# A change to a kernel

A Trainium2 kernel in raw Bass. Each change is traced through the code before it is run; then its result is given, and at the end why.

## The inputs

From the reference program:

~~~python
D_MODEL = 1024
BATCH = 1
SEQ = 256
DEPTH = 2
N_A_LAYERS = DEPTH // 2
N_B_LAYERS = DEPTH - N_A_LAYERS
POOL_WINDOWS = (2, 4, 8, 16)
N_POOL_GROUPS = len(POOL_WINDOWS)
POOL_GROUP = D_MODEL // N_POOL_GROUPS
HEAD_DIM = 64
N_HEADS = D_MODEL // HEAD_DIM
MOBA_BLOCK = 256
MOBA_TOPK = 3
Q_BLOCK = 128
NUM_BUCKETS = 32
MAX_DISTANCE = 128
D_FF = -(-8 * D_MODEL // (3 * 256)) * 256
EPS = 1e-6
DEPTH_2 = 1
F32 = jnp.float32
RMS_EPS = 1e-6
N_ATTN_HEADS = 8
ATTN_HEAD_DIM = 64
ATTN_W = N_ATTN_HEADS * ATTN_HEAD_DIM
IDX_HEADS = 16
IDX_DIM = 32
IDX_Q = IDX_HEADS * IDX_DIM
TOPK_MAX = 256
Q_BLOCK_2 = 64
N_BUCKETS = 32
RWKV_HEADS = 8
RWKV_HEAD = 64
RWKV_W = RWKV_HEADS * RWKV_HEAD
DECAY_LORA = 64
ICLR_LORA = 64
GATE_LORA = 128
RWKV_IN = 3 * RWKV_W + DECAY_LORA + ICLR_LORA + GATE_LORA
GN_EPS = 64e-5
RWKV_START = 3 * ATTN_W + IDX_Q + IDX_DIM + IDX_HEADS
N_IN = RWKV_START + RWKV_IN + 2 * D_MODEL
N_EXPERTS = 64
N_GROUPS = 8
TOPK_GROUPS = 4
MOE_TOPK = 8
def setup_inputs(seed=0):
    out = dict(first_inputs(seed))
    for name, value in second_inputs(seed + 1).items():
        if name != "x":
            out[name + "_2"] = value
    return out
def setup_inputs(seed=0):
    import zlib
    import numpy as np
    out = dict(_drawn_inputs(seed))
    spreads = {}
    factors = {'norm1_g_2': 2.681,
     'k_k_2': 47.576,
     'k_a_2': 4.667,
     'lnx_g_2': 30.829,
     'lnx_b_2': 23.595,
     'final_g_2': 7.565,
     'norm2_g_2': 4.289}
    for name, (base, spread) in spreads.items():
        noise = np.random.default_rng([zlib.crc32(name.encode()), seed]).standard_normal(out[name].shape)
        drawn = base * np.exp(spread * noise) if base else spread * noise
        out[name] = jnp.asarray(drawn.astype(out[name].dtype))
    for name, factor in factors.items():
        out[name] = (out[name] * factor).astype(out[name].dtype)
    return out
~~~

## The kernel

This version passes the check below. Parts that the changes do not touch are left out, as marked.

~~~python
import math
from contextlib import ExitStack
import numpy as np
import concourse.bass as bass
from concourse import mybir
F32 = mybir.dt.float32
BF16 = mybir.dt.bfloat16
F32R = mybir.dt.float32r
I32 = mybir.dt.int32
ALU = mybir.AluOpType
ACT = mybir.ActivationFunctionType
AX_XYZ = mybir.AxisListType.XYZ
AX_X = mybir.AxisListType.X
P = 128
T = 256
# ... lines 16 to 20 left out
HEADS_1, HEADS_2, HEAD = 16, 8, 64
ATTN_W = HEADS_2 * HEAD
# ... lines 23 to 33 left out
SHIFTS = 32
# ... lines 35 to 76 left out
N_VEC = _n
# ... lines 78 to 87 left out
def constants():
    c = np.zeros((P, N_CONST), np.float32)
# ... lines 90 to 105 left out
    put("slots", np.broadcast_to(np.arange(CAP) - NOT_CHOSEN, (P, CAP)))
# ... lines 107 to 109 left out
def bias_selector():
# ... lines 111 to 115 left out
    m = np.zeros((BUCKETS + 1, 2 * T), np.float32)
# ... lines 117 to 119 left out
def pool_inverse_counts():
    t = np.arange(T)
    rows = [1.0 / np.minimum(t + 1, w).astype(np.float32) for w in WINDOWS]
    return np.broadcast_to(np.stack(rows).astype(np.float32)[None], (P, 4, T)).copy()
def build(nc, xT, vec, consts, selector, inv_count, pool_w, ws, ada, rel, lora, router, router_bias, experts, final_row, out):
    bias_line = nc.dram_tensor("bias_line", (HEADS_1 + HEADS_2, SHIFTS, 2 * T), F32, kind="Internal").ap()
    gate_row = nc.dram_tensor("gate_row", (1, D), F32, kind="Internal").ap()
    dense_rows = nc.dram_tensor("dense_rows", (EXPERTS, T), F32, kind="Internal").ap()
    with ExitStack() as ctx:
# ... lines 129 to 135 left out
        scr = sb("scr", [P, 14600])
        x = sb("x", [P, KC, T])
        vecs = sb("vecs", [P, N_VEC])
        con = sb("con", [P, N_CONST])
        ones = sb("ones", [P, P])
        zeros = sb("zeros", [P, 512], BF16)
        rt = sb("rt", [P, T])
        rinv = sb("rinv", [P, T])
        small = sb("small", [P, 72])
# ... lines 145 to 147 left out
        relw = sb("relw", [BUCKETS + 1, HEADS_1 + HEADS_2])
        banks = ctx.enter_context(nc.psum_tensor("banks", [P, 8, 512], F32))
        B = [banks[:, i, :] for i in range(8)]
# ... lines 151 to 162 left out
        def vcol(name, c):
            return vecs[:, VEC[name][0] + c:VEC[name][0] + c + 1]
# ... lines 165 to 168 left out
        eps, gn_eps, eps_squared = small[:, 0:1], small[:, 1:2], small[:, 36:37]
# ... lines 170 to 185 left out
        nmax, rsum, rrec1, rrec2 = (small[:, lo:lo + 8].rearrange("p (b h s) -> p b h s", b=2, h=2) for lo in (2, 10, 40, 20))
        v1, bias1 = view(8448, TB, D), view(10496, HEADS_1, T)
# ... lines 188 to 197 left out
        csil, csig = small[:, 64:72], small[:, 28:36]
        line_sb, sel_sb = view(13952, 2 * T), view(0, 2 * T)
        both_norms, squared = view(9984, KC, P), small[:, 40:48]
# ... lines 201 to 216 left out
        bias2, mask2 = spare(4608, HEADS_2, T), spare(11776, 384)
# ... lines 218 to 228 left out
        gn_root, gn_inverse, gn_rows = small[:, 2:18], small[:, 20:36], view(2048, 2 * AC * TB, HEAD)
        inv_t, xm = view(6432, NCH * AC, CH), view(7456, NCH * AC, CH)
        gst, rhs_u, u_sb = view(8480, 2, AC, CH), view(8992, AC, CH), view(9248, AC, CH)
        keep = small[:, 20:34]
        power, power_before, chunk_mask = view(6432, AC, T), view(7456, AC, T), rinv[:]
        p_end = small[:, 40:56].rearrange("p (a b) -> p a b", a=AC)
# ... lines 235 to 251 left out
        beyond, flag = small[:, 58:59], small[:, 59:60].bitcast(I32)
# ... lines 253 to 265 left out
        slot_gate = [small[:, 56 + q:57 + q] for q in range(2)]
# ... lines 267 to 276 left out
        sum_floor = small[:, 48:50]
# ... lines 278 to 280 left out
        sums, root, inverse = small[:, 40:44].rearrange("p (a b) -> p a b", a=TB), small[:, 44:46], small[:, 46:48]
        landed = [sem(f"weights_landed{i}") for i in range(RING)]
        w_used = sem("weights_used")
        x_loaded, vec_loaded, const_loaded, sel_loaded, pool_loaded = (sem(s) for s in ("x_loaded", "vec_loaded", "const_loaded", "sel_loaded", "pool_loaded"))
        sq_ready, ss_ready, rt_ready, h_ready, x_ready = (sem(s) for s in ("sq_ready", "ss_ready", "rt_ready", "h_ready", "x_ready"))
        ones_ready, pe_step, line_copied, line_stored, bias_loaded = (sem(s) for s in ("ones_ready", "pe_step", "line_copied", "line_stored", "bias_loaded"))
# ... lines 287 to 327 left out
        dve_step, act_step = sem("dve_step"), sem("act_step")
# ... lines 329 to 350 left out
        def by_bank(a):
            return a.rearrange("p (a b) t -> p a b t", a=2)
        def by_parity(a):
            return a.rearrange("p (x i) t -> p i x t", i=2)
        def tile_masks(name, lo=0, n=NCH * AC):
            a = CONST[name][0] + lo
            return con[:, a:a + CH].unsqueeze(1).broadcast_to([P, n, CH])
        H_BASE = {2: 8, 5: 24, 6: 32}
        SQ_BASE = {0: 0, 1: 4, 2: 8, 3: 12, 4: 16, 6: 20, 7: 24}
        X_BASE = {1: 0, 2: 4, 3: 8, 4: 12, 6: 16, 7: 20}
        H_PARTS = {1: 0, 3: 4 * KC}
        KV_PARTS, HQ_PARTS, O1_PARTS, IN_PARTS = KC, 2 * KC, 3 * KC, 5 * KC
        O2_PARTS, RW_PARTS, MIXED_PARTS = 6 * KC, 6 * KC + AC, 7 * KC
        MOD_BANKS = (B[7], B[4], B[7], B[4], B[3])
        def mod_lanes(g):
            return MOD_BANKS[g][:, 0:3 * LANES * len(MOD_GROUPS[g])]
        PROJ_BANKS = [B[5], B[7], B[4]]
        U_V1, U_K1 = 0, 8
        U_Z = 24
        def proj_bank(u):
            return B[5 + u % 2] if u < U_Z else PROJ_BANKS[u % 3]
        BR_GROUP = 48
        W_IW, W_IK, W_ZR, W_V, W_Q, W_GATE = 0, 5, 6, 20, 24, 32
        def win_hi_of(i):
            if W_V <= i < W_Q:
                return v2_cols[:, (i - W_V) * TILE:(i - W_V + 1) * TILE]
            return (win_hi if i < W_Q else win_late)[i % 4]
        def win_lo_of(i):
            if W_V <= i < W_Q:
                return v2_lo_cols[:, (i - W_V) * TILE:(i - W_V + 1) * TILE]
            place, cols = win_tile(i)
            return slot_lo[place][:, cols]
        def win_tile(i):
            return PLACE[S_WIN + i // 3], slice(i % 3 * TILE, (i % 3 + 1) * TILE)
        IW_AT, IDX_AT, LO_AT, LORA_AT, DECAY_AT, KK_AT, KK_SQRT_AT, EXP_AT, BONUS_AT = 3, (8, 11, 14, 17), 16, 18, 20, 30, 31, 32, 35
        V_PAIRS = KC // 2
        KQ_TILES = 2 * KC
        WO_ORDER = (0, 2, 1, 3, 5, 4, 6, 7)
        def wo_part(dc):
            return V_PAIRS + KQ_TILES + WO_ORDER.index(dc)
        def wo_slot(dc):
            return PLACE[S_O + dc // 3], slice(dc % 3 * TILE, (dc % 3 + 1) * TILE)
        def load_toeplitz(eng, dst, first, heads, signal):
            for a in range(P // SHIFTS):
                start = first * SHIFTS * 2 * T + P - 1 - SHIFTS * a
                src = bass.AP(bias_line.tensor, start, [[2 * T - 1, SHIFTS], [SHIFTS * 2 * T, heads], [1, T]])
# ... lines 397 to 406 stand in the diff
            def load_ada(a):
                p = ADA_PLACE[a]
                sp.dma_start(ring[:, p * SLOT:(p + 1) * SLOT], ada[a]).then_inc(landed[p], 16)
# ... lines 410 to 422 stand in the diff
            def tile_done(n):
                return U_K1 + n + 1
            for n in range(1, 7):
                load(n)
            for n in range(7, RING):
                load_after(n, ada_used, n - 6)
            for n in range(RING, S_KVQ + 4):
                load_after(n, w_used, n - RING + 1)
            for a in (*MOD_GROUPS[1], *MOD_GROUPS[2]):
                sp.wait_ge(w_used, S_KVQ - RING + ADA_PLACE[a] + 1)
                load_ada(a)
            for a, n in zip((*MOD_GROUPS[1], *MOD_GROUPS[2]), (*range(S_KVQ + 4, S_KVQ + 8), S_O, S_O + 1)):
                load_after(n, ada_used, a + 1)
            load(S_O + 2)
            for n in range(5):
                load_after(S_FFN2 + n, proj_ready, tile_done(3 + 3 * n))
            load(S_FFN2 + 5)
            load_after(S_FFN2 + 6, s_ready, HEADS_1 // 2)
            for n in range(S_FFN2 + 7, N_SLOTS):
                if n == S_WIN + 10:
                    sp.wait_ge(w_used, S_WIN + 4)
                    sp.dma_start(loraw, lora).then_inc(bias2_lora_loaded, 16)
                    load_toeplitz(sp, bias2, HEADS_1, HEADS_2, bias2_lora_loaded)
                    sp.wait_ge(mod_ready, 5)
                    with nc.allow_non_contiguous_dma(reason="one column a chunk"):
                        sp.dma_start(gate_row.rearrange("a (c p) -> p (a c)", p=P), mod[:, 40:48]).then_inc(rows_loaded, 16)
                if n == S_WIN + 3:
                    for a in (*MOD_GROUPS[3], *MOD_GROUPS[4]):
                        sp.wait_ge(w_used, S_FFN2 + RING + FROM_THREE.index(ADA_PLACE[a]) + 1)
                        load_ada(a)
                if S_WIN + 3 <= n < S_WIN + 10 and PLACE[n] in ADA_PLACE[10:]:
                    load_after(n, ada_used, 11 + ADA_PLACE[10:].index(PLACE[n]))
                else:
                    load_after(n, w_used, TENANT[n] + 1 if n >= S_FFN2 + RING else S_FFN2)
            def load_gate_up(u, e):
                sp.dma_start(unit(u)[:, 0:GATE_UP], experts[e, :, 0:GATE_UP]).then_inc(gu_landed[u], 16)
            def load_down(u, e):
                sp.dma_start(unit(u)[:, GATE_UP:], experts[e, :, GATE_UP:]).then_inc(down_landed[u], 16)
            for u, (done, count) in enumerate(((y_ready, NCH), (br_ready, 3), (res_ready, 4 + 2), (res_ready, 4 + KC))):
                if u == 1:
                    sp.wait_ge(rw_ready, 1)
                if u == 2:
                    sp.wait_ge(res_ready, 4 + 3)
                    sp.dma_start(SHARED_UNIT, experts[0]).then_inc(shared_landed, 16)
                sp.wait_ge(done, count)
                load_gate_up(u, 1 + u)
# ... lines 469 to 496 left out
        def _(pool):
            pool.wait_ge(line_stored, 16)
            pool.wait_ge(proj_ready, U_K1)
            load_toeplitz(pool, bias1, 0, HEADS_1, bias_loaded)
# ... lines 501 to 552 left out
        def _(pe):
            def wait_slot(n):
                pe.wait_ge(landed[PLACE[n]], 16 * LOADS[n])
            def norm_sum(k, bank=B[6], weights=lambda c: ones[:]):
                for g in range(4):
                    pe.wait_ge(sq_ready, SQ_BASE[k] + g + 1)
                    for c in (2 * g, 2 * g + 1):
                        mm = nc.tensor.matmul(bank[:, 0:T], weights(c), sq[:, c, :], start=(c == 0), stop=(c == KC - 1))
                mm.then_inc(ss_ready, 1)
            def clear_y():
                for b in range(4):
                    nc.tensor.matmul(B[b], zeros[:, 0:P], zeros[:], start=True, stop=False, skip_group_check=True)
# ... lines 565 to 569 left out
            def down(w, a):
                for tb in range(TB):
                    for half in range(2):
                        mm = nc.tensor.matmul(B[2 * tb + half], a[:, tb * P:(tb + 1) * P], w(half), start=False, stop=False, skip_group_check=True)
                return mm
            def three(out, hi, lo, move_hi, move_lo, start, stop):
                nc.tensor.matmul(out, hi, move_hi, start=start, stop=False, skip_group_check=True)
                nc.tensor.matmul(out, hi, move_lo, start=False, stop=False, skip_group_check=True)
                return nc.tensor.matmul(out, lo, move_hi, start=False, stop=stop, skip_group_check=True)
# ... lines 579 to 597 left out
                            for c in range(KC):
                                part = slice(c * P, (c + 1) * P)
                                mm = three(B[c // 2][:, c % 2 * T:c % 2 * T + T], w[:, part], lo[:, part], act_hi[a], act_lo[a], False, False)
                            mm.then_inc(w_used, 1)
            def tile_w(base, i):
                return slot(base + i // 3)[:, i % 3 * TILE:(i % 3 + 1) * TILE]
            def attention_steps(n0, q_of, k_of, v, ex, pts, o_banks, o_free):
                def rows(p):
                    return slice(p * HEAD, (p + 1) * HEAD)
                def scores(j):
                    if n0 + j:
                        pe.wait_ge(s_used, n0 + j)
                    for p in range(2):
                        nc.tensor.matmul(B[p][:, 0:T], q_of(j)[rows(p), P:T], k_of(j)[rows(p), :], start=True, stop=True)
                    for p in range(2):
                        mm = nc.tensor.matmul(B[p][:, T:T + P], q_of(j)[rows(p), 0:P], k_of(j)[rows(p), 0:P], start=True, stop=True)
                    mm.then_inc(s_ready, 1)
                def turn(a):
                    pe.wait_ge(p_ready, n0 + a + 1)
                    for p in range(2):
                        for d, s in ((0, T), (P, 0), (2 * P, P)):
                            mm = nc.tensor.transpose(B[2 + p][:, d:d + P], ex[a % len(ex)][:, p, s:s + P], ident)
                    mm.then_inc(pt_ready, 1)
                def values(a):
                    b = o_banks[a % len(o_banks)]
                    pe.wait_ge(pts_ready, n0 + a + 1)
                    if a >= len(o_banks):
                        o_free(a - len(o_banks) + 1)
                    head = [slice((2 * a + p) * HEAD, (2 * a + p + 1) * HEAD) for p in range(2)]
                    for p in range(2):
                        nc.tensor.matmul(b[rows(p), 0:T], v[:, 0, head[p]], pts[:, p, 0:T], start=True, stop=False, skip_group_check=True)
                    for p in range(2):
                        mm = nc.tensor.matmul(b[rows(p), P:T], v[:, 1, head[p]], pts[:, p, T:T + P], start=False, stop=True, skip_group_check=True)
                    mm.then_inc(o_ready, 1)
                return scores, turn, values
            def modulation(g, c0, c1):
                slots = MOD_GROUPS[g]
                n = LANES * 3 * len(slots)
                chunk = 4 * n
                lo = ADA_PLACE[slots[0]] * SLOT
                for c in range(c0, c1):
                    first, last = c * chunk // SLOT, ((c + 1) * chunk - 1) // SLOT
                    for a in slots[first:last + 1]:
                        pe.wait_ge(landed[ADA_PLACE[a]], 16 * ADA_LOADS[a])
                    for r in range(4):
                        mm = nc.tensor.matmul(mod_lanes(g)[LANES * r:LANES * (r + 1), :], csil[:, c:c + 1].broadcast_to([P, LANES]), ring[:, lo + c * chunk + r * n:lo + c * chunk + (r + 1) * n],
# ... lines 644 to 653 stand in the diff
            pe.wait_ge(pool_loaded, 32)
            for g in range(4):
                pe.wait_ge(pool_d, g + 1)
                for e in range(2):
                    for c in range(2):
                        mm = nc.tensor.matmul(B[g][:, e * T:(e + 1) * T], poolw[:, g, c, e * P:(e + 1) * P], h[:, 2 * g + c, :], start=(c == 0), stop=(c == 1))
                mm.then_inc(pool_y, 1)
            modulation(0, 6, KC)
            norm_sum(1)
            ffn(S_FFN1, 1, 0)
            modulation(1, 0, 3)
            norm_sum(2)
            modulation(1, 3, KC)
            pe.wait_ge(mod_ready, 1)
            modulation(2, 0, KC)
            def proj_three(u, stationary, moving, ready=None, n=T):
                bank = proj_bank(u)
                if u >= U_Z:
                    pe.wait_ge(proj_used, u - 2)
                elif u >= 2:
                    pe.wait_ge(proj_used, u - 1)
                for c in range(KC):
                    if ready is not None:
                        pe.wait_ge(h_lo_ready, ready + c + 1)
                    mm = three(bank[:, 0:n], *stationary(c), *moving(c), c == 0, c == KC - 1)
                mm.then_inc(proj_ready, 1)
            for g in range(V_PAIRS):
                pe.wait_ge(kvq_w_lo, g + 1)
                w_hi, w_lo = (w.rearrange("p (t c m) -> p t c m", t=2, c=KC) for w in (v_hi[g % 2], v_lo[g]))
                for tb in range(TB):
                    tokens = slice(tb * P, (tb + 1) * P)
                    proj_three(U_V1 + 2 * g + tb, lambda c: (kv_hi[:, c, tokens], kv_lo[:, c, tokens]), lambda c: (w_hi[:, :, c, :], w_lo[:, :, c, :]),
                               KV_PARTS if g == tb == 0 else None)
            def key_query_tile(n):
                pe.wait_ge(kvq_w_lo, V_PAIRS + n + 1)
                i = KC + n
                w_hi, w_lo = kq_hi[n % 3], slot_lo[PLACE[S_KVQ + i // 3]][:, i % 3 * TILE:(i % 3 + 1) * TILE]
                of_hi, of_lo = (kv_hi, kv_lo) if n % 2 == 0 else (hq_hi, hq_lo)
                proj_three(U_K1 + n, lambda c: (w_hi[:, c * P:(c + 1) * P], w_lo[:, c * P:(c + 1) * P]), lambda c: (of_hi[:, c, :], of_lo[:, c, :]),
                           HQ_PARTS if n == 1 else None)
            def out_products(dc, c0, c1):
                pe.wait_ge(kvq_w_lo, wo_part(dc) + 1)
                place, cols = wo_slot(dc)
                w_hi, w_lo = wo_hi[dc], slot_lo[place][:, cols]
                for c in range(c0, c1):
                    w = slice(c * P, (c + 1) * P)
# ... lines 700 to 707 left out
            pairs_1 = HEADS_1 // 2
# ... lines 709 to 738 left out
            norm_sum(3)
# ... lines 740 to 742 left out
            norm_sum(4, B[7], lambda c: both_norms[:, c, :])
            modulation(3, 2, 4)
            norm_sum(4)
# ... lines 746 to 765 left out
            for i in range(48):
# ... lines 767 to 778 left out
                if i == LORA_AT:
                    pe.wait_ge(relu_ready, 4)
                    pe.wait_ge(bias2_lora_loaded, 16 + 16 * P // SHIFTS)
# ... lines 782 to 815 left out
            scores, turn, values = attention_steps(HEADS_1 // 2, lambda j: q2[:, j, :], lambda j: k2[:, j, :], v2, ex2, pts2, B[4:6], lambda n: pe.wait_ge(o_copied, HEADS_1 // 2 + n))
            pairs_2 = HEADS_2 // 2
# ... lines 818 to 825 left out
            pe.wait_ge(o_copied, (HEADS_1 + HEADS_2) // 2)
# ... lines 827 to 830 left out
            def pairs(b0, fn):
                for c in range(NCH):
                    for x in range(2):
                        for i in range(2):
                            for p in range(2):
                                n = (2 * c + x) * CH
                                lhs, rhs = fn(2 * x + i, half_rows(p), slice(c * CH, (c + 1) * CH))
                                mm = nc.tensor.matmul(B[b0 + i][token_rows(i, p), n:n + CH], lhs, rhs, start=True, stop=True, skip_group_check=True)
# ... lines 839 to 848 left out
            for c in range(NCH):
                for d in range(2):
                    for p in range(2):
                        n, rows, t = (2 * c + d) * CH, half_rows(p), slice(c * CH, (c + 1) * CH)
                        mm = nc.tensor.matmul(B[2][rows, n:n + CH], b5[rows, 2 * d + 1, t], b4[rows, 2 * d + 1, t], start=True, stop=True, skip_group_check=True)
# ... lines 854 to 865 left out
            def level_x_products(half):
                for n, lo, i, p in level_blocks(half):
                    rows = token_rows(i, p)
                    mm = nc.tensor.matmul(B[2 * half + i][half_rows(p), lo:lo + CH], m_lev[rows, n, :], inv[rows, n, :], start=True, stop=True, skip_group_check=True)
                return mm
            def level_inv_products(half):
                for n, lo, i, p in level_blocks(half):
                    rows = half_rows(p)
                    mm = nc.tensor.matmul(B[2 * half + i][token_rows(i, p), T + lo:T + lo + CH], inv_t[rows, n, :], xm[rows, n, :], start=True, stop=True, skip_group_check=True)
                return mm
            def level_inv_t_products(half):
                for n, lo, i, p in level_blocks(half):
                    rows, lo = half_rows(p), i * T + lo
                    mm = nc.tensor.matmul(B[4 + half][rows, lo:lo + CH], xm[rows, n, :], inv_t[rows, n, :], start=True, stop=True, skip_group_check=True)
                return mm
            def level(n, last):
                for half in range(2):
                    pe.wait_ge(level_m, 2 * n + (half + 1))
                    pe.wait_ge(inv_ready, 4 * n + (INV_SET + 2 * half - 3))
                    pe.sem_inc(pe_step, 1)
                    level_x_products(half).then_inc(level_x, 1)
                for half in range(2):
                    pe.wait_ge(inv_ready, 4 * n + (INV_SET + 2 * half - 2))
                    pe.wait_ge(x_copied, 2 * n + (half + 1))
                    pe.sem_inc(pe_step, 1)
# ... lines 891 to 899 left out
            def products(b0, out_rows, lhs, rhs, start, stop):
                for x in range(2):
                    for i in range(2):
                        for p in range(2):
                            mm = nc.tensor.matmul(B[b0 + i][out_rows(i, p), x * CH:(x + 1) * CH], lhs(x, i, p), rhs(x, i, p), start=start and x == 0, stop=stop, skip_group_check=True)
# ... lines 905 to 977 left out
            norm_sum(6)
# ... lines 979 to 1013 left out
            nc.tensor.matmul(B[6][:, EXPERTS:2 * EXPERTS], before, mask_e[:, 1, :], start=True, stop=False, skip_group_check=True)
            nc.tensor.matmul(B[6][:, EXPERTS:2 * EXPERTS], ones[:], mask_e[:, 0, :], start=False, stop=True, skip_group_check=True).then_inc(rank_ready, 1)
# ... lines 1016 to 1027 left out
            def spread_out(k):
                for tb in range(TB):
                    for half in range(2):
                        for part in (out_hi, out_lo):
                            mm = nc.tensor.matmul(B[2 * tb + half], spread[k % 2][:, tb * P:(tb + 1) * P], part[:, half * 512:(half + 1) * 512], start=False, stop=False, skip_group_check=True)
# ... lines 1033 to 1050 left out
            def octet(i, o, first=False, last=False):
                def count(each, more=0):
                    return 2 * each * i + (each * o + more)
                for k in range(4):
# ... lines 1055 to 1058 left out
                    for c in range(KC):
                        for j, u in enumerate(us):
                            at = CAP * (2 * k + j)
                            mm = nc.tensor.matmul(B[4][CAP * j:CAP * (j + 1), :], gathered_h[o][:, c, at:at + CAP], unit(u)[:, c * 512:(c + 1) * 512],
                                                  start=(c == 0), stop=(c == KC - 1), skip_group_check=True)
# ... lines 1064 to 1081 left out
                    for half in range(2):
                        for f in range(2):
                            for j, u in enumerate(us):
                                lo = GATE_UP + f * D + half * 512
                                mm = nc.tensor.matmul(B[6 + half][CAP * j:CAP * (j + 1), :], act_pt[:, f, CAP * j:CAP * (j + 1)], unit(u)[:, lo:lo + 512],
                                                      start=(f == 0), stop=(f == 1), skip_group_check=True)
# ... lines 1088 to 1114 left out
        def _(act):
            def load_table(func):
                nc.scalar.activation(small[:, 60:61], eps, func)
            def norm_squares(k, weight=None, before_last=None):
                if k:
                    load_table(ACT.Sqrt)
                for g in range(4):
                    if before_last is not None and g == 3:
                        before_last()
                    if k == 0:
                        act.wait_ge(x_loaded, 16)
                    else:
                        act.wait_ge(x_ready, X_BASE[k] + g + 1)
                    if weight is not None:
                        nc.scalar.activation(h_hi[:, 2 * g, :], x[:, 2 * g, :], ACT.Copy, scale=vcol(weight, 2 * g))
                        nc.scalar.activation(h_hi[:, 2 * g + 1, :], x[:, 2 * g + 1, :], ACT.Copy, scale=vcol(weight, 2 * g + 1)).then_inc(h_hi_ready, 1)
                    nc.scalar.activation(sq[:, 2 * g:2 * g + 2, :], x[:, 2 * g:2 * g + 2, :], ACT.Square).then_inc(sq_ready, 1)
                act.wait_ge(ss_ready, k + 1)
                bank, floor = (B[7], eps_squared) if k == 4 else (B[6], eps)
                nc.scalar.activation(rt[:], bank[:, 0:T], ACT.Sqrt, scale=1.0 / D, bias=floor).then_inc(rt_ready, 1)
                if k in (1, 3, 6):
                    load_table(ACT.Silu if k < 6 else ACT.Sigmoid)
            def ffn_start(base):
                act.wait_ge(landed[PLACE[base]], 16 * LOADS[base])
                nc.scalar.activation(gu_hi[0], slot(base)[:, 0:2 * TILE], ACT.Copy).then_inc(gu_hi_ready, 1)
            def ffn(base, done):
                def first_part(dst, s, lo, hi, signal):
                    nc.scalar.activation(dst, slot(base + s)[:, lo:hi], ACT.Copy).then_inc(signal, 1)
                def split_gate_up(s, i):
                    act.wait_ge(landed[PLACE[base + s]], 16 * i + 16 * LOADS[base + s])
                    first_part(gu_hi[s % 2], s, 0, 2 * TILE, gu_hi_ready)
                with act.Fori(0, 2) as i:
                    for s in range(RING):
                        if s + 1 < RING:
                            split_gate_up(s + 1, i)
                        act.wait_ge(gr_ready, RING * i + (done + s + 1))
                        nc.scalar.activation(gated[:, s % 2, :], gated[:, s % 2, :], ACT.Silu).then_inc(sig_ready, 1)
                        first_part(down_hi[s % 2], s, 2 * TILE, SLOT, down_hi_ready)
                    with act.If(i < 1):
                        split_gate_up(0, 1)
            def evacuate(u, dst, n=T, func=ACT.Copy):
                act.wait_ge(proj_ready, u + 1)
                nc.scalar.activation(dst, proj_bank(u)[:, 0:n], func).then_inc(proj_used, 1)
            def attention_steps(n0, oT, ex, pts, o_banks):
                def exponentials(j):
                    act.wait_ge(max_ready, n0 + j + 1)
                    for p in range(2):
                        for b, cols in ((0, slice(0, T)), (1, slice(T, T + P))):
                            e = ex[j % len(ex)][:, p, cols]
                            ins = nc.scalar.activation(e, e, ACT.Exp, bias=nmax[:, j % 2, b, p:p + 1], accum_out=rsum[:, j % 2, b, p:p + 1])
                    ins.then_inc(exp_ready, 1)
                def outputs(a):
                    act.wait_ge(o_ready, n0 + a + 1)
                    nc.scalar.activation(oT[:, a, :], o_banks[a % len(o_banks)][:, 0:T], ACT.Copy).then_inc(o_copied, 1)
                def turned_weights(a):
                    act.wait_ge(pt_ready, n0 + a + 1)
# ... lines 1171 to 1182 stand in the diff
            ffn(S_FFN1, 0)
            def first_parts(dst, t0, nt):
                for n in range(t0, t0 + nt):
                    if n % 3 == 0:
                        act.wait_ge(landed[PLACE[S_KVQ + n // 3]], 16 * LOADS[S_KVQ + n // 3])
                lo = SLOT * PLACE[S_KVQ] + t0 * TILE
                nc.scalar.activation(dst, ring[:, lo:lo + nt * TILE], ACT.Copy).then_inc(kvq_w_hi, 1)
            first_parts(v_hi[0], 0, 2)
            norm_squares(2)
            for c in range(0, KC, 2):
                act.wait_ge(h_ready, H_BASE[2] + c + 2)
                nc.scalar.activation(kv_hi[:, c:c + 2, :], h[:, c:c + 2, :], ACT.Copy).then_inc(h_hi_ready, 1)
            first_parts(v_hi[1], 2, 2)
            def keys_queries_parts(n):
                first_parts(kq_hi[n % 3], KC + n, 1)
            for g in range(V_PAIRS):
                for tb in range(TB):
                    evacuate(U_V1 + 2 * g + tb, v1[:, tb, 2 * g * P:(2 * g + 2) * P])
                if g + 2 < V_PAIRS:
                    first_parts(v_hi[g % 2], 2 * g + 4, 2)
                if g == V_PAIRS - 2:
                    keys_queries_parts(0)
                    keys_queries_parts(1)
                    act.wait_ge(h_ready, H_BASE[2] + 2 * KC)
                    for c in range(0, KC, 2):
                        nc.scalar.activation(hq_hi[:, c:c + 2, :], hq[:, c:c + 2, :], ACT.Copy).then_inc(h_hi_ready, 1)
            def out_part(dc):
                act.wait_ge(landed[wo_slot(dc)[0]], 16 * LOADS[S_O + dc // 3])
                nc.scalar.activation(wo_hi[dc], slot(S_O + dc // 3)[:, wo_slot(dc)[1]], ACT.Copy).then_inc(kvq_w_hi, 1)
            exponentials, outputs, turned_weights = attention_steps(0, o1_hi, ex, pts, B[4:5])
            pairs_1 = HEADS_1 // 2
            for j in range(pairs_1 + 3):
                if 2 * j + 2 < KQ_TILES:
                    keys_queries_parts(2 * j + 2)
                if j < pairs_1:
                    evacuate(U_K1 + 2 * j, k_pair[j % 2])
                if j == pairs_1 - 1:
                    out_part(0)
                    out_part(2)
                if j >= 3:
                    outputs(j - 3)
                if 2 * j + 3 < KQ_TILES:
                    keys_queries_parts(2 * j + 3)
                if 1 <= j <= pairs_1:
                    exponentials(j - 1)
                if j < pairs_1:
# ... lines 1229 to 1241 left out
            norm_squares(3, "norm_ffn1", before_last=gate_up_part)
            ffn(S_FFN2, FFN_CHUNKS)
            norm_squares(4)
# ... lines 1245 to 1255 left out
            nc.scalar.activation(rt[:], B[6][:, 0:T], ACT.Sqrt, scale=1.0 / D, bias=eps).then_inc(rt_ready, 1)
# ... lines 1257 to 1270 left out
            for i, d in enumerate(dsts):
# ... lines 1272 to 1275 left out
                if i == LO_AT:
                    act.wait_ge(shifted, 2)
                    nc.scalar.activation(lo_t[0:64, 0, :], lo_t[0:64, 0, :], ACT.Tanh).then_inc(lora_in, 1)
                    nc.scalar.activation(lo_t[:, 1, :], lo_t[:, 1, :], ACT.Sigmoid).then_inc(lora_in, 1)
                if i == DECAY_AT:
                    act.wait_ge(lora_out, 1)
                    for c in range(AC):
                        mm = nc.scalar.activation(b1[:, c, :], B[c // 2][:, c % 2 * T:c % 2 * T + T], ACT.Sigmoid, bias=vcol("decay_w0", c))
                    mm.then_inc(decay_ready, 1)
                    act.wait_ge(lora_out, 2)
                    for c in range(AC):
                        mm = nc.scalar.activation(b5[:, c, :], B[2 + c // 2][:, c % 2 * T:c % 2 * T + T], ACT.Sigmoid, bias=vcol("iclr_a0", c))
# ... lines 1288 to 1309 left out
                else:
                    evacuate(u, d, func=ACT.Copy if i < W_GATE else ACT.Sigmoid)
# ... lines 1312 to 1315 left out
            exponentials, outputs, turned_weights = attention_steps(HEADS_1 // 2, o2, ex2, pts2, B[4:6])
            pairs_2 = HEADS_2 // 2
# ... lines 1318 to 1376 left out
            norm_squares(6)
            act.wait_ge(logits_ready, 1)
            nc.scalar.activation(score_t[0:EXPERTS, :], B[0][0:EXPERTS, 0:T], ACT.Sigmoid).then_inc(scores_ready, 1)
# ... lines 1380 to 1386 left out
            for f in range(2):
                act.wait_ge(gu_ready, 2 * FFN_CHUNKS + f + 1)
                nc.scalar.activation(sig_s[f], B[1 + f][:, 0:T], ACT.Sigmoid).then_inc(sig_ready, 1)
# ... lines 1390 to 1396 left out
            def octet(i, o, last=False):
                def count(each, more=0):
                    return 2 * each * i + (each * o + more)
                for k in range(4):
                    act.wait_ge(pair_gu, count(4, k + 1))
                    nc.scalar.activation(sig_p, B[4][:, 0:T], ACT.Sigmoid).then_inc(pair_sig, 1)
# ... lines 1403 to 1437 left out
            with act.If(overflow > 0):
                with act.Fori(0, EXPERTS // UNITS) as i:
                    for s in range(2 * UNITS):
                        act.wait_ge(dense_gu, 2 * UNITS * i + (s + 1))
                        nc.scalar.activation(sig_f[:, s % 2, :], B[4 + s % 2][:, 0:T], ACT.Sigmoid).then_inc(dense_sig, 1)
# ... lines 1443 to 1449 left out
        def _(dve):
# ... lines 1451 to 1503 left out
            def attention_steps(n0, bias, extra, ex, rrec):
                late, early, buffers = slice(0, T), slice(T, T + P), len(ex)
                def biased(j):
# ... lines 1507 to 1512 left out
                    m.then_inc(s_used, 1)
                    dve.wait_ge(s_used, n0 + j + 1)
                    if extra is not None:
                        then(nc.vector.tensor_tensor(e, e, extra.unsqueeze(1).broadcast_to([P, 2, 384]), ALU.add))
                    nc.vector.tensor_reduce(nmax[:, j % 2, 0, :], e[:, :, late], AX_X, ALU.max, negate=True)
                    nc.vector.tensor_reduce(nmax[:, j % 2, 1, :], e[:, :, early], AX_X, ALU.max, negate=True).then_inc(max_ready, 1)
                def normalized(j):
                    dve.wait_ge(exp_ready, n0 + j + 1)
                    then(nc.vector.reciprocal(rrec[:, j % 2], rsum[:, j % 2]))
                    for p in range(2):
                        for b, cols in ((0, late), (1, early)):
                            weights = ex[j % buffers][:, p, cols]
                            ins = nc.vector.tensor_scalar(weights, weights, rrec[:, j % 2, b, p:p + 1], None, ALU.mult)
                    ins.then_inc(p_ready, 1)
                return biased, normalized
            def add_modulation(g):
                dve.wait_ge(const_loaded, 16)
                dve.wait_ge(ada_used, MOD_GROUPS[g][-1] + 1)
                cols = slice(3 * MOD_GROUPS[g][0], 3 * (MOD_GROUPS[g][-1] + 1))
                n = cols.stop - cols.start
                lanes = mod_lanes(g).rearrange("p (t l) -> p t l", l=LANES)
                then(nc.vector.tensor_tensor(lanes, lanes, cst("lane").unsqueeze(1).broadcast_to([P, n, LANES]), ALU.mult))
                then(nc.vector.tensor_reduce(mod[:, cols], lanes, AX_X, ALU.add))
                nc.vector.tensor_tensor(mod[:, cols], mod[:, cols], vecs[:, VEC["ada_b"][0] + cols.start:VEC["ada_b"][0] + cols.stop], ALU.add).then_inc(mod_ready, 1)
            def scale_columns(dst, col, g, waves):
                dve.wait_ge(mod_ready, waves)
                then(nc.vector.scalar_tensor_tensor(dst[:], mod[:, col:col + 8], 1.0, vecs[:, VEC[g][0]:VEC[g][1]], ALU.add, ALU.mult))
            def attention_residual(b):
                dve.wait_ge(res_ready, b + 1)
                xb = x[:, 2 * b:2 * b + 2, :]
                nc.vector.tensor_tensor(xb, B[b].rearrange("p (a t) -> p a t", a=2), xb, ALU.add).then_inc(x_ready, 1)
            nc.vector.memset(ones[:], 1.0)
            nc.vector.memset(zeros[:], 0.0)
            nc.vector.memset(eps, EPS)
            nc.vector.memset(eps_squared, EPS * EPS)
            then(nc.vector.memset(gn_eps, GN_EPS))
            nc.vector.memset(hp[:, :, 0:PAD], 0.0).then_inc(ones_ready, 1)
            dve.wait_ge(vec_loaded, 16)
            dve.wait_ge(csil_ready, 1)
            nc.vector.tensor_tensor(csil, csig, vecs[:, VEC["c"][0]:VEC["c"][1]], ALU.mult).then_inc(csil_ready, 1)
            norm_scale(0, lambda c: vcol("norm_mixer0", c), lambda c: hp[:, c, PAD:])
            dve.wait_ge(h_ready, KC)
            W = PAD + T
            then(nc.vector.tensor_tensor(pw_b[:, :, 1:W], hp[:, :, 1:W], hp[:, :, 0:W - 1], ALU.add))
            then(nc.vector.tensor_tensor(pw_c[:, 2:, 3:W], pw_b[:, 2:, 3:W], pw_b[:, 2:, 1:W - 2], ALU.add))
# ... lines 1558 to 1563 stand in the diff
                then(nc.vector.tensor_tensor(hg, win, icnt[:, g:g + 1, :].broadcast_to([P, 2, T]), ALU.mult))
                nc.vector.tensor_tensor(hg, hg, hp[:, 2 * g:2 * g + 2, PAD:], ALU.subtract).then_inc(pool_d, 1)
            def pool_residual(g):
                dve.wait_ge(pool_y, g + 1)
                for e in range(2):
                    c = 2 * g + e
                    last = nc.vector.scalar_tensor_tensor(x[:, c, :], B[g][:, e * T:(e + 1) * T], vcol("pool_scale", c), x[:, c, :], ALU.mult, ALU.add)
                last.then_inc(x_ready, 1)
            def second_part(n, dst, hi, at):
                dve.wait_ge(kvq_w_hi, n + 1)
                lo = SLOT * PLACE[S_KVQ] + at
                nc.vector.tensor_tensor(dst, ring[:, lo:lo + dst.shape[-1]], hi.bitcast(F32), ALU.subtract).then_inc(kvq_w_lo, 1)
            def value_parts(g):
                second_part(g, v_lo[g], v_hi[g % 2], 2 * TILE * g)
            def keys_queries_parts(n):
                i = KC + n
                second_part(V_PAIRS + n, slot_lo[PLACE[S_KVQ + i // 3]][:, i % 3 * TILE:(i % 3 + 1) * TILE], kq_hi[n % 3], i * TILE)
            def first_start(split, h_lo_pair):
                pool_residual(0)
                pool_residual(1)
                split()
                dve.wait_ge(line_stored, 16)
                h_lo_pair(0)
                pool_residual(2)
                h_lo_pair(1)
                pool_residual(3)
                h_lo_pair(2)
                h_lo_pair(3)
                add_modulation(0)
            ffn(S_FFN1, 0, 1, "norm_ffn0", first_start, meanwhile=lambda: value_parts(0))
            dve.wait_ge(rt_ready, 3)
            then(nc.vector.reciprocal(rinv[:], rt[:]))
            for c in range(0, KC + 4, 2):
                if c < KC:
                    for n in (c, c + 1):
                        nc.vector.scalar_tensor_tensor(h[:, n, :], x[:, n, :], vcol("kv_norm", n), rinv[:], ALU.mult, ALU.mult).then_inc(h_ready, 1)
                if c >= 4:
                    n = c - 4
                    dve.wait_ge(h_hi_ready, (KV_PARTS + n) // 2 + 1)
                    nc.vector.tensor_tensor(kv_lo[:, n:n + 2, :], h[:, n:n + 2, :], kv_hi[:, n:n + 2, :].bitcast(F32), ALU.subtract).then_inc(h_lo_ready, 2)
            value_parts(1)
            for c in range(KC):
                nc.vector.scalar_tensor_tensor(hq[:, c, :], x[:, c, :], vcol("norm_mixer1", c), rinv[:], ALU.mult, ALU.mult).then_inc(h_ready, 1)
            value_parts(2)
            value_parts(3)
            keys_queries_parts(0)
# ... lines 1610 to 1621 left out
            pairs_1 = HEADS_1 // 2
            for j in range(pairs_1 + 3):
# ... lines 1624 to 1627 left out
                if j == 1:
                    add_modulation(1)
                    add_modulation(2)
                    dve.wait_ge(bias_loaded, 16 * P // SHIFTS)
# ... lines 1632 to 1655 left out
            def both_norms_weights():
                scale_columns(scale1, 8, "norm1_g", 2)
                final = vecs[:, VEC["final_norm"][0]:VEC["final_norm"][1]]
                nc.vector.tensor_scalar(keep, vecs[:, VEC["tshift_mu"][0]:VEC["tshift_mu"][1]], -1.0, 1.0, ALU.mult, ALU.add)
# ... lines 1660 to 1663 left out
                nc.vector.tensor_copy(both_norms, squared.unsqueeze(2).broadcast_to([P, KC, P])).then_inc(both_ready, 1)
# ... lines 1665 to 1760 left out
            dve.wait_ge(bias2_lora_loaded, 16 + 16 * P // SHIFTS)
            dve.wait_ge(lora_out, 3)
            biased, normalized = attention_steps(HEADS_1 // 2, bias2, mask2, ex2, rrec2)
            pairs_2 = HEADS_2 // 2
# ... lines 1765 to 1798 left out
            for c in range(NCH - 1):
# ... lines 1800 to 1802 left out
                pc = p_end[:, :, c].rearrange("p (x i) -> p i x", i=2).unsqueeze(3).broadcast_to([P, 2, 2, CH])
# ... lines 1804 to 1817 left out
            nc.vector.tensor_copy(gn_rows, gn_inverse.unsqueeze(2).broadcast_to([P, 2 * AC * TB, HEAD])).then_inc(roots_ready, 1)
# ... lines 1819 to 1850 left out
            then(nc.vector.tensor_tensor(choice, score_e, rbias.unsqueeze(1).broadcast_to([P, TB, EXPERTS]), ALU.add))
# ... lines 1852 to 1866 left out
            then(nc.vector.tensor_tensor(by_group(choice), by_group(choice), gwork.unsqueeze(3).broadcast_to([P, TB, GROUPS, 8]), ALU.add))
# ... lines 1868 to 1890 left out
            def build_pick(buf, e):
                by_token = rank_e[:, :, e] if isinstance(e, slice) else rank_e[:, :, bass.ds(e, OCTET)]
                slots = cst("slots").unsqueeze(1).unsqueeze(1).broadcast_to([P, TB, OCTET, CAP])
                dst = pick[buf].rearrange("p a (e s) -> p a e s", e=OCTET)
                nc.vector.tensor_tensor(dst, slots, by_token.unsqueeze(3).broadcast_to([P, TB, OCTET, CAP]), ALU.is_equal).then_inc(pick_ready, 1)
# ... lines 1896 to 1989 left out
def slots_of(tiles):
    n = -(-len(tiles) // 3) * 3
    out = np.zeros((n, P, TILE), np.float32)
# ... lines 1993 to 2004 left out
def layout(i):
    i = {k: np.asarray(v) for k, v in i.items()}
    vecs = {"norm_mixer0": i["norm_mixer"][0], "norm_mixer1": i["norm_mixer"][1], "norm_ffn0": i["norm_ffn"][0],
# ... lines 2008 to 2020 left out
    iw_tile = np.concatenate([iw, np.zeros((D, P - IDX_HEADS), np.float32)], 1)
# ... lines 2022 to 2025 left out
    rel = np.concatenate([np.concatenate([i["rel_bias"], i["rel_bias_2"]], 1), np.ones((1, HEADS_1 + HEADS_2), np.float32)], 0)
# ... lines 2027 to 2033 left out
    return {
        "xT": i["x"][0].T.reshape(KC, P, T).transpose(1, 0, 2),
        "vec": np.concatenate([columns(vecs[name]) for name, _ in VEC_PARTS], 1),
# ... lines 2037 to 2047 left out
        "final_row": vecs["final_g"].reshape(1, D),
# ... lines 2049 to 2059 left out
~~~

## The check

Each version is built for the chip and then run in the instruction-level simulator with its race detector on. The run must end, and the outputs must be finite and agree with the reference within bounds. A version can fail by a data race, a semaphore race, a deadlock, NaN or inf, wrong values, a read of memory that it has not written, or a refusal by the build. The simulator fills memory that was never written with NaN and refuses most reads of bytes that still belong to an earlier tile.

## Change 1, to the kernel above

~~~diff
--- before.py
+++ after.py
@@ -397,10 +397,10 @@
                 eng.dma_start(dst[SHIFTS * a:SHIFTS * (a + 1)], src).then_inc(signal, 16)
         @block.sync
         def _(sp):
+            sp.dma_start(x[:], xT).then_inc(x_loaded, 16)
+            sp.dma_start(vecs[:], vec).then_inc(vec_loaded, 16)
             sp.dma_start(sel_sb[0:BUCKETS + 1, :], selector).then_inc(sel_loaded, 16)
             sp.dma_start(relw[:], rel).then_inc(sel_loaded, 16)
-            sp.dma_start(vecs[:], vec).then_inc(vec_loaded, 16)
-            sp.dma_start(x[:], xT).then_inc(x_loaded, 16)
             sp.dma_start(icnt, inv_count).then_inc(pool_loaded, 16)
             def load(n):
                 sp.dma_start(slot(n), ws[n]).then_inc(landed[PLACE[n]], 16)
@@ -410,13 +410,13 @@
             load_ada(0)
             load_ada(1)
             sp.dma_start(poolw, pool_w).then_inc(pool_loaded, 16)
+            sp.wait_ge(line_copied, 1)
+            heads = HEADS_1 + HEADS_2
+            sp.dma_start(bias_line, line_sb[0:heads, :].unsqueeze(1).broadcast_to([heads, SHIFTS, 2 * T])).then_inc(line_stored, 16)
             load_ada(2)
             load_ada(3)
             load(0)
-            sp.wait_ge(line_copied, 1)
-            heads = HEADS_1 + HEADS_2
             sp.dma_start(con[:], consts).then_inc(const_loaded, 16)
-            sp.dma_start(bias_line, line_sb[0:heads, :].unsqueeze(1).broadcast_to([heads, SHIFTS, 2 * T])).then_inc(line_stored, 16)
             def load_after(n, signal, value):
                 sp.wait_ge(signal, value)
                 load(n)
@@ -644,10 +644,14 @@
                                               start=(c == 0), stop=(c == KC - 1), skip_group_check=True, tile_position=(0, LANES * r))
                     if (c + 1) * chunk // SLOT > first:
                         mm.then_inc(ada_used, 1)
+            def keep_clock(n):
+                for _ in range(n):
+                    nc.tensor.matmul(B[5], zeros[:, 0:P], zeros[:], start=True, stop=True, skip_group_check=True)
             pe.wait_ge(ones_ready, 1)
+            keep_clock(9)
+            norm_sum(0)
             pe.wait_ge(sel_loaded, 32)
             nc.tensor.matmul(B[7][0:HEADS_1 + HEADS_2, :], relw[:], sel_sb[0:BUCKETS + 1, :], start=True, stop=True).then_inc(pe_step, 1)
-            norm_sum(0)
             pe.wait_ge(csil_ready, 2)
             pe.wait_ge(line_copied, 1)
             modulation(0, 0, 6)
@@ -1171,12 +1175,13 @@
                     nc.scalar.activation(pts, banks[:, 2:4, 0:384], ACT.Copy).then_inc(pts_ready, 1)
                 return exponentials, outputs, turned_weights
             act.wait_ge(ones_ready, 1)
+            nc.scalar.activation(small[:, 61:62], eps, ACT.Sigmoid)
             act.wait_ge(vec_loaded, 16)
             nc.scalar.activation(csig, vecs[:, VEC["c"][0]:VEC["c"][1]], ACT.Sigmoid).then_inc(csil_ready, 1)
             load_table(ACT.Sqrt)
+            norm_squares(0)
             act.wait_ge(pe_step, 1)
             nc.scalar.activation(line_sb[0:HEADS_1 + HEADS_2, :], B[7][0:HEADS_1 + HEADS_2, :], ACT.Copy).then_inc(line_copied, 1)
-            norm_squares(0)
             act.wait_ge(pool_d, 4)
             ffn_start(S_FFN1)
             norm_squares(1, "norm_ffn0")
@@ -1558,6 +1563,7 @@
             then(nc.vector.tensor_tensor(pw_b[:, 4:, 7:W], pw_c[:, 4:, 7:W], pw_c[:, 4:, 3:W - 4], ALU.add))
             then(nc.vector.tensor_tensor(pw_c[:, 6:, 15:W], pw_b[:, 6:, 15:W], pw_b[:, 6:, 7:W - 8], ALU.add))
             dve.wait_ge(pool_loaded, 32)
+            dve.wait_ge(pe_step, 1)
             for g in range(4):
                 win = (pw_b, pw_c)[g % 2][:, 2 * g:2 * g + 2, PAD:]
                 hg = h[:, 2 * g:2 * g + 2, :]
~~~

### Trace

1. Hunks in order.
   - sync, start: `x` and `vecs` loads move ahead of `sel_sb` and `relw`; semaphores x_loaded, vec_loaded, sel_loaded.
   - sync, later: the wait on line_copied and the `bias_line` store move ahead of load_ada(2), load_ada(3), load(0) and the `con` load.
   - PE: nine bf16 matmuls of `zeros` into B[5]; `norm_sum(0)` (B[6]) moves ahead of the selector matmul (B[7], pe_step).
   - ACT: a Sigmoid into small[:, 61:62]; `norm_squares(0)` moves ahead of the pe_step wait and the `line_sb` copy.
   - DVE: `dve.wait_ge(pe_step, 1)` before the pool loop writes `h`.

2. Load order. The targets x, vecs and relw are own tensors; `sel_sb` is `view(0, 2 * T)`. The counts stay x_loaded 16, vec_loaded 16, sel_loaded 32 (two DMAs, waited only at 32), pool_loaded 32 (icnt and poolw, waited only at 32). No wait rests on issue order between these DMAs. Closed.

3. Can sync's earlier wait on line_copied close a cycle? line_copied comes from ACT after norm_squares(0). That needs x_loaded 16 (issued first) and ss_ready 1. PE gives ss_ready after ones_ready 1 and sq_ready 1 to 4, all from ACT's four Square steps. PE then needs sel_loaded 32, issued before the sync wait, and raises pe_step to 1; ACT copies and raises line_copied. Nothing there needs load_ada(2), load(0) or con. PE's `modulation(0, 0, 6)` also waits line_copied, after the selector matmul. DVE waits const_loaded only in add_modulation. No cycle.

4. Does DVE feed that chain? It gives ones_ready before any wait on another engine; csil_ready goes 1 by ACT, then 2 by DVE. PE asks for 2 only after the selector matmul. The new DVE wait needs pe_step 1, whose producer sits behind norm_sum(0), not behind pool_d. Closed.

5. Can another increment satisfy pe_step >= 1? The printed others, `pe.sem_inc(pe_step, 1)` in `level`, are far later on PE, past waits that need pool_d. The value 1 marks only the selector matmul, attached to it.

6. keep_clock: `zeros` is [P, 512] BF16, memset before the hp memset that raises ones_ready, with a `then` on gn_eps between. PE waits ones_ready 1. The output is 512 fp32 columns, one bank. Next printed users of B[5] are PE products with start=True for projections, whose readers wait on proj_ready; no reader of B[5] exists at this point. All nine writes are on one engine, and the Trainium skill (TensorE page) states that MATMULs complete in program order. Closed.

7. B[6] and B[7]: ACT's sqrt reads B[6] after ss_ready 1 while PE may write B[7], another bank. ACT copies B[7] after pe_step 1; modulation writes B[7] only after line_copied 1. Closed.

8. ACT's Sigmoid writes column 61. The printed small columns are 56 to 60 and 64 to 71 nearby; none covers 61. `eps` is memset before ones_ready. The operand is a legal [P, 1] SBUF view. Table contents do not depend on it.

9. Who now overwrites `sel_sb` (words 0 to 511) before the selector matmul reads it? Formerly ACT's pe_step wait preceded sq, and through rt_ready all of hp, pw_b, pw_c and h. Now sq, hp, pw_b and pw_c are written with no such wait; h keeps one. For hp: its pad memset `hp[:, :, 0:PAD]` was already unordered with the sel_sb DMA, and rows of PAD + T words put a pad into any 512-word span inside hp, so such an overlap would have raced before. For sq, pw_b and pw_c the placing lines are left out. The wait stands exactly before the first `h` write, which fits h lying at word 0 and being the only overlay; the view lines that would prove this are not printed.

10. Who touches `line_sb` (13952 to 14463)? ACT now writes it beside DVE's hp and pw work. That work already ran with no wait on line_stored in the passing code while the DMA read line_sb; an overlap would have been reported. The same holds for sq and h. `dve.wait_ge(line_stored, 16)` still precedes h_lo_pair(0), and gpsimd still waits line_stored 16 before reading bias_line.

11. rt and x values: the norm reads sq after sq_ready, DVE scales after rt_ready, and vec_loaded 16 is waited before vcol. x_ready and the h bases are unchanged in count.

12. Weighing: no certain fault is found. The riskiest new access is the early overwrite of scratch under the selector; `dve.wait_ge(pe_step, 1)` closes it for h, while sq and the pw buffers rest on unprinted addresses. If one of those overlays sel_sb, a data race would come first. The forecast is a pass.

Verdict before the run: it passes the check (chance of passing: 85 in 100).

### Result

The version passed the check. It also gave the right result on a Trainium2 chip.

## Why change 1 passed

A near version failed with a data race:

~~~text
RaceCondition: Single-core race (core 0)
WRITE(scr) without proper synchronization with prior op READ(scr) which is PE instruction #18, but this WRITE is only synchronized with PE instructions through #17.
Prior Instruction I-735 :  PE Matmult wait:S[sel_loaded]>=32 out=[dt.float32@banks_set+3584:[[4096, 24], [1, 512]]] in=[dt.float32@scr_set:[[14600, 33], [1, 512]], dt.float32@relw_set:[[24, 33], [1, 24]]] start_tensor_calc=True stop_tensor_calc=True tile_size=(64, 32) tile_position=(0, 0)  update:S[pe_step]++1
[cut]
~~~

From that version to this one:

~~~diff
--- before.py
+++ after.py
@@ -1564,4 +1564,5 @@
             then(nc.vector.tensor_tensor(pw_c[:, 6:, 15:W], pw_b[:, 6:, 15:W], pw_b[:, 6:, 7:W - 8], ALU.add))
             dve.wait_ge(pool_loaded, 32)
+            dve.wait_ge(pe_step, 1)
             for g in range(4):
                 win = (pw_b, pw_c)[g % 2][:, 2 * g:2 * g + 2, PAD:]
~~~

Change 1 moves `norm_sum(0)` on PE and `norm_squares(0)` on ACT ahead of the selector matmul and its copy. Before the change, ACT waited for `pe_step` before its Squares. The chain through `sq_ready`, `ss_ready` and `rt_ready` therefore placed DVE's later work after PE's read of `sel_sb`, which is `view(0, 2 * T)` in `scr`. After the change, that chain ends one matmul short.

The near message shows this in numbers. Nine `keep_clock` matmuls and eight of `norm_sum(0)` make 17, and `mm.then_inc(ss_ready, 1)` sits on the seventeenth. The selector matmul, with `update:S[pe_step]++1`, is #18. It reads 512 words of `scr` from word 0 on 33 partitions. The racing WRITE was "only synchronized with PE instructions through #17".

The message, as cut here, does not name the writer. It is likely the first multiply into `h`, because the two versions differ only by `dve.wait_ge(pe_step, 1)` directly before the loop that writes `hg`. The increment is attached to the matmul itself, and the Trainium skill's PSUM page says that engine-attached updates fire on completion. The wait adds no cycle, since the selector matmul needs only early DMAs and `norm_sum(0)`, none of which needs the pool loop.

The trace in hindsight. The forecast was right. Step 9 decided it: it asked who overwrites `sel_sb` once ACT's wait has moved and named `dve.wait_ge(pe_step, 1)` as the guard of `h`. Step 3 is false where it says "ones_ready 1 and sq_ready 1 to 4, all from ACT's four Square steps": `ones_ready` is raised by DVE's memset of `hp[:, :, 0:PAD]`, as step 4 has it. Steps 9 and 10 rested on view addresses in left-out lines and on inference from the passing version. The pass settles for the race detector that `sq`, `pw_b` and `pw_c` need no further wait against the selector read, and the near race supports that the guarded write does overlay it.

To carry over. When a matmul that reads shared scratch is moved behind the one whose semaphore later writers rely on, count which PE instruction each writer's wait really covers, and look for a wait on the moved read before the first write over its bytes.
